# A change to a kernel

A Trainium2 kernel in raw Bass. Each change is traced through the code before it is run; then its result is given, and at the end why.

## The inputs

From the reference program:

~~~python
D_MODEL = 1024
BATCH = 1
SEQ = 256
DEPTH = 1
HEAD_DIM = 64
DIL_PAIRS = ((128, 1), (512, 4), (2048, 16))
DIL_HEADS_PER_GROUP = 4
DIL_HEADS = DIL_HEADS_PER_GROUP * len(DIL_PAIRS)
DIL_WIDTH = DIL_HEADS * HEAD_DIM
DIL_OUT_WIDTH = DIL_HEADS_PER_GROUP * HEAD_DIM
SWA_WINDOW = 128
SWA_Q_HEADS = 8
SWA_KV_HEADS = 2
SWA_Q_WIDTH = SWA_Q_HEADS * HEAD_DIM
SWA_KV_WIDTH = SWA_KV_HEADS * HEAD_DIM
ROPE_THETA = 500000.0
ROPE_DIM = HEAD_DIM // 4
D_FF = 4 * D_MODEL
BLOCK = 128
EPS = 1e-6
NEG = -1e30
IN_SIZES = (DIL_WIDTH, DIL_WIDTH, DIL_WIDTH, SWA_Q_WIDTH, SWA_KV_WIDTH, SWA_KV_WIDTH, D_MODEL, D_MODEL)
IN_WIDTH = sum(IN_SIZES)
DEPTH_2 = 2
MIX_WIDTH = D_MODEL
DIFF_WIDTH = MIX_WIDTH // 2
DIFF_HEADS = DIFF_WIDTH // (2 * HEAD_DIM)
SWA_WIDTH = MIX_WIDTH - DIFF_WIDTH
SWA_Q_HEADS_2 = SWA_WIDTH // HEAD_DIM
SWA_GROUP = SWA_Q_HEADS_2 // SWA_KV_HEADS
WINDOW = 128
D_FF_2 = ((8 * D_MODEL // 3 + 127) // 128) * 128
ROPE_THETA_2 = 10000.0
LN_EPS = 1e-5
def setup_inputs(seed=0):
    out = dict(first_inputs(seed))
    for name, value in second_inputs(seed + 1).items():
        if name != "x":
            out[name + "_2"] = value
    return out
def setup_inputs(seed=0):
    import zlib
    import numpy as np
    out = dict(_drawn_inputs(seed))
    spreads = {}
    factors = {'ln1_g': 8.0,
     'q_norm_a': 8.0,
     'k_norm_a': 8.0,
     'q_norm_b': 8.0,
     'k_norm_b': 8.0,
     'sinks': 64.0,
     'ln2_g': 9.488,
     'diff_lambda_2': 2.891,
     'diff_subln_g_2': 8.0,
     'swa_sink_2': 64.0}
    for name, (base, spread) in spreads.items():
        noise = np.random.default_rng([zlib.crc32(name.encode()), seed]).standard_normal(out[name].shape)
        drawn = base * np.exp(spread * noise) if base else spread * noise
        out[name] = __import__('jax').numpy.asarray(drawn.astype(out[name].dtype))
    for name, factor in factors.items():
        out[name] = (out[name] * factor).astype(out[name].dtype)
    return out
~~~

## The kernel

This version passes the check below. Parts that the changes do not touch are left out, as marked.

~~~python
import math
from contextlib import ExitStack
import numpy as np
import concourse.bass as bass
from concourse import mybir
P = 128
# ... lines 7 to 12 stand in the diff
DIL_W = 768
DIL_G, DIL_SLOTS = 3, 4
V1, QB1, KB1, VB1, QKV1 = 2 * DIL_W, 3 * DIL_W, 3 * DIL_W + 512, 3 * DIL_W + 640, 3 * DIL_W + 768
FF1 = 4 * DM
N2 = 2304
DK2, DV2, SQ2, SK2, SV2 = 512, 1024, 1536, 2048, 2176
FF2 = 2816
LAYERS = 2
KV = 2
ALPHA = (2.0 * LAYERS) ** 0.25
EPS1, EPS2 = 1e-6, 1e-5
LAMBDA_INIT = [0.8 - 0.6 * math.exp(-0.3 * l) for l in range(LAYERS)]
# ... lines 25 to 34 left out
BW = 512
UB = 4 * BW
# ... lines 37 to 48 left out
FFN_S = FF2 // FFN_H
# ... lines 50 to 52 left out
U_MLP = U_WOUT1 + 4
# ... lines 54 to 57 left out
L_UNITS = L_FFN2 + 3 * FFN_S
U_ALL = U_LAYER + LAYERS * L_UNITS
UNITS = 16
XT1 = 3
# ... lines 62 to 64 left out
XT_BANKS, XT_BANKS_MIX = (4, 5, 6, 7), (6, 7, 2, 3)
# ... lines 66 to 72 left out
DIFF_SCORES = {9 + 2 * j: HALF + 2 * j for j in range(4)}
DIFF_TURNS = {13 + 2 * j: HALF + 2 * j for j in range(4)}
DIFF_OUTS = {15 + 2 * j: HALF + 2 * j for j in range(4)}
ATT_HI = {0: 6, 2: 7, 4: 8, 6: 9, 8: 10, 10: 11, 16: 12, 17: 13, 19: 14}
# ... lines 77 to 82 stand in the diff
def mlp_down(s):
    return U_MLP + (4 * s + 4 if s < MLP_S - 1 else 4 * s + 2)
def up_index(g):
    return g - 1 if g < MLP_S else g - 2 - (g - MLP_S) // FFN_S
# ... lines 87 to 94 left out
FIRST_RING, RING = (0, 1, 2, 3, 4), (2, 3, 5, 6, 0, 1)
SLOT_OF = [FIRST_RING[u % 5] if u < U_MLP else RING[(u - U_MLP) % 6] for u in range(U_ALL)]
def earlier(u):
    return max((v for v in range(u) if SLOT_OF[v] == SLOT_OF[u]), default=None)
def turn_of(u):
    return sum(SLOT_OF[v] == SLOT_OF[u] for v in range(u + 1))
# ... lines 101 to 109 left out
def build(nc, x, positions, ln1_g, w_in, q_norm_a, k_norm_a, q_norm_b, k_norm_b, sinks, w_branch_a,
# ... lines 111 to 125 left out
    out_r = out[0].rearrange("(t p) n -> p t n", p=P)
    ctx = ExitStack()
    with ctx:
# ... lines 129 to 132 left out
        def sem(name):
            return ctx.enter_context(nc.semaphore(name))
        KB = 1024
# ... lines 136 to 146 left out
        wlo = [sb(f"wlo{j}", [P, UB], F32R, at=a) for j, a in enumerate(raw_at)]
        whi = [sb(f"whi{j}", [P, UB], F32R, at=a) for j, a in enumerate(hi_at)]
        xres = sb("xres", [P, TT, DM], at=at_xres)
        xt_both = sb("xt_both", [P, 2, KD, TOK], F32R, at=at_xt)
        xt_hi, xt_lo = xt_both[:, 0], xt_both[:, 1]
        ht_hi = [sb(f"ht_hi{j}", [P, BW // P, TOK], F32R, at=a) for j, a in enumerate((at_ht, at_spare))]
        ht_lo = [sb(f"ht_lo{j}", [P, BW // P, TOK], F32R, at=a + 4 * KB) for j, a in enumerate((at_ht, at_spare))]
        ln_g = sb("ln_g", [P, DM], at=at_ln)
        ln_b = sb("ln_b", [P, DM], at=at_ln + 4 * KB)
# ... lines 156 to 167 left out
        squares = sb("squares", [P, TT, DM], at=at_att)
        cent = sb("cent", [P, TT, DM], at=at_att + 16 * KB)
# ... lines 170 to 185 left out
        def little(name, shape, dt=F32):
            at = where[0]
            where[0] += -(-math.prod(shape[1:]) * (2 if dt == BF16 else 4) // 32) * 32
            assert where[0] <= at_xres
            return sb(name, shape, dt, at)
        mask = little("mask", [P, 6, TOK], BF16)
        ident = little("ident", [P, P])
# ... lines 193 to 201 left out
        cosb = little("cosb", [P, TT, ROPES])
        sinb = little("sinb", [P, TT, ROPES])
        half = little("half", [P, 24])
        ssum = little("ssum", [P, 24])
# ... lines 206 to 211 stand in the diff
        g_cols = little("g_cols", [P, KD])
        top = little("top", [P, 4, 2])
        ntop = little("ntop", [P, 4, 2])
        nsink = little("nsink", [P, 4, 2])
        scratch = little("scratch", [P, 1])
# ... lines 217 to 220 left out
        sink2 = little("sink2", [P, LAYERS, 8])
        neg_sink2 = little("neg_sink2", [P, LAYERS, 8])
        dlam = little("dlam", [P, LAYERS, 4, HD])
        dprod = little("dprod", [P, LAYERS, 2, HD])
        dsum = little("dsum", [P, LAYERS, 2])
        dexp = little("dexp", [P, LAYERS, 2])
        lam = little("lam", [P, LAYERS])
        one_lam = little("one_lam", [P, LAYERS, 2])
        subg = little("subg", [P, LAYERS, 2 * HD])
        dss = little("dss", [P, TT * 4])
        drs = little("drs", [P, TT * 4])
        mixed = proj1[:, :, DM:2 * DM]
        mix_b = proj1[:, :, 2 * DM:3 * DM]
        ps = ctx.enter_context(nc.psum_tensor("ps", [P, 8, BW], F32))
# ... lines 235 to 245 left out
        used = sem("used")
        x_loaded = [sem(f"x_loaded{t}") for t in range(TT)]
        const_loaded = sem("const_loaded")
        g_loaded = sem("g_loaded")
# ... lines 250 to 259 left out
        xt_src = sem("xt_src")
# ... lines 261 to 292 left out
        branch_tile0 = sem("branch_tile0")
        ht_hi_done = sem("ht_hi_done")
        ht_lo_done = sem("ht_lo_done")
        res_ready = sem("res_ready")
        mean_ready = sem("mean_ready")
# ... lines 298 to 303 stand in the diff
        def load(sp, u, dst, src):
            if EARLIER[u] is not None:
                sp.wait_ge(used, EARLIER[u] + 1)
            sp.dma_start(dst, src).then_inc(loaded[SLOT_OF[u]], 32)
        def rows_of(u, k=4):
            return raw[SLOT_OF[u]][:, :].rearrange("p (k n) -> p k n", k=k)
# ... lines 310 to 312 left out
        def load_rows(sp, u, src):
            load(sp, u, rows_of(u, 2), src)
        def load_columns(sp, u, w, col):
            load(sp, u, rows_of(u, KD), w[:, :, col:col + BW // 2])
        def load_ffn_in(sp, u, w, s):
# ... lines 318 to 321 left out
            for j in range(2):
                if EARLIER[u + j] is not None:
                    sp.wait_ge(used, EARLIER[u + j] + 1)
                for c in range(2):
                    sp.dma_start(rows_of(u + j)[:, :, c * FFN_H:(c + 1) * FFN_H],
                                 w[:, 4 * j:4 * j + 4, c * FF2 + s * FFN_H:c * FF2 + (s + 1) * FFN_H]
                                 ).then_inc(loaded[SLOT_OF[u + j]], 16)
        def load_branch_b(sp, u, j):
            if EARLIER[u] is not None:
                sp.wait_ge(used, EARLIER[u] + 1)
            for r in range(KV):
                sp.dma_start(rows_of(u, 2)[r * HD:(r + 1) * HD, :, :],
                             wb_r[r, :, 2 * j:2 * j + 2, :]).then_inc(loaded[SLOT_OF[u]], 16)
        def load_window_rows(sp, u, l, col):
            if EARLIER[u] is not None:
                sp.wait_ge(used, EARLIER[u] + 1)
            for r in range(KV):
                row = BW + r * 4 * HD
                sp.dma_start(rows_of(u)[r * HD:(r + 1) * HD, :, :],
                             w_out_2[l, row:row + 4 * HD, col:col + BW].rearrange("(g d) n -> d g n", d=HD)
                             ).then_inc(loaded[SLOT_OF[u]], 16)
        def load_ln(sp, n, l, j):
            if j == 1:
                sp.wait_ge(o_ready, UNITS * (l + 2))
            sp.wait_ge(xt_src, 4 * n + 4)
            sp.dma_start(ln_g[:, :], ln_g_2[l, j, :].partition_broadcast(P)).then_inc(g_loaded, 16)
            sp.dma_start(ln_b[:, :], ln_b_2[l, j, :].partition_broadcast(P)).then_inc(g_loaded, 16)
# ... lines 349 to 361 left out
        def _(sp):
            sp.dma_start(xres[:, 0, :], x_r[:, 0, :]).then_inc(x_loaded[0], 16)
            sp.dma_start(g_rows[:, :], ln1_g[0, :].rearrange("(k p) -> k p", p=P)).then_inc(g_rows_loaded, 16)
            for u in range(2):
                sp.dma_start(rows_of(u)[:, 0:2, :], w_in_r[:, 4 * u:4 * u + 2, 0:BW]).then_inc(half_loaded[u], 16)
                sp.dma_start(rows_of(u)[:, 2:4, :], w_in_r[:, 4 * u + 2:4 * u + 4, 0:BW]).then_inc(loaded[SLOT_OF[u]], 32)
            sp.dma_start(xres[:, 1, :], x_r[:, 1, :]).then_inc(x_loaded[1], 16)
# ... lines 369 to 375 left out
            sp.dma_start(ln_g[:, :], ln2_g[0, :].partition_broadcast(P)).then_inc(g_loaded, 16)
            for s in range(MLP_S):
                if s == 1:
                    sp.wait_ge(xt_src, 8)
# ... lines 380 to 389 left out
            for l in range(LAYERS):
                u, n = U_LAYER + L_UNITS * l, XT1 + 4 * l
# ... lines 392 to 395 left out
                load_strip(sp, u + L_PROJ + P_DK, w_in2_r[l], DK2)
                load_strip(sp, u + L_PROJ + P_DV, w_in2_r[l], DV2)
                for h in range(2):
                    load_window_rows(sp, u + L_WOUT + h, l, h * BW)
# ... lines 400 to 411 stand in the diff
                cols, k = slice(b * BW, (b + 1) * BW), 4 * (u % 2) + b
                m = act.activation(whi[j][:, cols], raw[j][:, cols], ACT.Copy, scale=g_cols[:, k:k + 1])
            return m
        def scaled_lo(dve, u, blocks):
            j = SLOT_OF[u]
            for b in blocks:
                cols, k = slice(b * BW, (b + 1) * BW), 4 * (u % 2) + b
                m = dve.scalar_tensor_tensor(wlo[j][:, cols], raw[j][:, cols], g_cols[:, k:k + 1],
                                             whi[j][:, cols].bitcast(F32), ALU.mult, ALU.subtract)
            return m
        def half_split_hi(act, u, h):
            act.wait_ge(half_loaded[u] if h == 0 else loaded[SLOT_OF[u]], 16 if h == 0 else 32)
# ... lines 424 to 427 left out
        def split_hi(act, u):
            j = SLOT_OF[u]
# ... lines 430 to 433 left out
            act.activation(whi[j][:, :], raw[j][:, :], ACT.Copy).then_inc(hi_done, 1)
        def split_lo(dve, u):
            j = SLOT_OF[u]
# ... lines 437 to 440 left out
            dve.tensor_tensor(wlo[j][:, :], raw[j][:, :], whi[j][:, :].bitcast(F32), ALU.subtract).then_inc(lo_done, 1)
        def split_lo_half(dve, u, h):
            j, part = SLOT_OF[u], slice(h * UB // 2, (h + 1) * UB // 2)
# ... lines 444 to 446 left out
            else:
                m = dve.tensor_tensor(wlo[j][:, part], raw[j][:, part], whi[j][:, part].bitcast(F32), ALU.subtract)
# ... lines 449 to 451 left out
        def rotate(eng, x1, x2, cos, sin, t1, t2, t3, t4):
# ... lines 453 to 456 left out
            eng.drain()
            eng.tensor_tensor(x1, t1, t2, ALU.subtract)
            return eng.tensor_tensor(x2, t3, t4, ALU.add)
        def rsqrt(pool, dst, src, scale, eps, done):
            pool.tensor_scalar(dst, src, scale, eps, ALU.mult, ALU.add)
            pool.drain()
            pool.tensor_tensor(dst, dst, half[:, 0:dst.shape[-1]], ALU.pow).then_inc(done, 1)
        def norm_pool(pool, q):
            for t in range(TT):
                pool.wait_ge(var_ready, 2 * q + t + 1)
                rsqrt(pool, lrs[:, t:t + 1], mv[:, t, 1:2], 1.0 / DM, EPS2 / ALPHA ** 2, lrs_ready)
        def rms_pool(pool, i):
            for t in range(TT):
                pool.wait_ge(rms_sum, 2 * i + t + 1)
                rsqrt(pool, lrs[:, t:t + 1], mv[:, t, 1:2], 1.0 / DM, EPS1, rms_rstd)
        @block.gpsimd
        def _(pool):
            pool.memset(ident[:, :], 0.0)
            pool.drain()
            pool.affine_select(out=ident[:, :], in_=ident[:, :], compare_op=ALU.not_equal, fill=1.0,
                               base=0, pattern=[[-1, P]], channel_multiplier=1).then_inc(ident_ready, 1)
            pool.memset(half[:, :], -0.5)
            pool.memset(one_lam[:, :, :], 1.0)
            pool.wait_ge(hi_done, 2)
            with nc.allow_non_contiguous_dma(reason="positions, one to a partition"):
                pool.dma_start(pos_i[:, 0, :], positions.rearrange("a (t p) -> p (a t)", p=P)).then_inc(const_loaded, 16)
                pool.dma_start(pos_i[:, 1, :], positions_2.rearrange("a (t p) -> p (a t)", p=P)).then_inc(const_loaded, 16)
            for j, g in enumerate((q_norm_a, k_norm_a, q_norm_b, k_norm_b)):
                pool.dma_start(gain[:, j, :], g[0, :].partition_broadcast(P)).then_inc(const_loaded, 16)
# ... lines 486 to 489 left out
            for j, f in enumerate(INV_FREQ):
# ... lines 491 to 493 left out
            pool.drain()
            rms_pool(pool, 0)
            pool.drain()
            pool.tensor_scalar(hrs[:, :], lrs[:, :], 0.5, None, ALU.mult).then_inc(half_rstd, 1)
# ... lines 498 to 504 left out
            pool.drain().then_inc(mask_pool, 1)
            for i, (heads, _) in enumerate(NORMS):
                pool.wait_ge(head_ss, i + 1)
                rsqrt(pool, rstd[:, 0:heads], ssum[:, 0:heads], 1.0 / HD, EPS1, head_rstd)
            for s in range(S1_GATES, S1):
                pool.wait_ge(proj_out, 2 * s + 2)
                g = gates[:, :, (s - S1_GATES) * BW:(s - S1_GATES + 1) * BW]
                pool.tensor_scalar(g, g, 0.5, 0.5, ALU.mult, ALU.add).then_inc(gate_half, 1)
            rms_pool(pool, 1)
            for l in range(LAYERS):
                q = 3 * l
                norm_pool(pool, q)
                for j in range(HALF):
# ... lines 518 to 524 stand in the diff
                for p in range(at, at + n):
                    if p % KD == KD - 1:
                        reads.setdefault(i + 1, []).append((S1_SOLID + p // (2 * KD), p // KD % 2))
                at += n
            assert at == 2 * KD * (S1 - S1_SOLID)
            return reads
        def xt_bank(banks, t, b, m):
            return ps[:, banks[2 * t + b], 0:m * P].rearrange("p (k n) -> p k n", k=m)
        def xt_act(act, n, tiles=KD, toks=range(TT), banks=XT_BANKS, halves=range(2)):
            for t in toks:
                for b in halves:
                    m = min(4, tiles - 4 * b)
                    act.wait_ge(xt_tr, 4 * n + 2 * t + b + 1)
                    act.activation(xt_hi[:, 4 * b:4 * b + m, t * P:(t + 1) * P], xt_bank(banks, t, b, m),
# ... lines 539 to 541 left out
        def read_strip(act, done, parts, banks, func, scale):
            act.wait_ge(used, done)
            for t in range(TT):
                for col, width, dst in parts:
                    src, d = ps[:, banks[t], col:col + width], dst(t)
                    if len(d.shape) == 3:
                        src = src.rearrange("p (g d) -> p g d", d=HD)
                    m = act.activation(d, src, func, scale=scale[:, t:t + 1])
# ... lines 550 to 572 left out
        def read_gate_tile(act, s, t):
# ... lines 574 to 576 left out
            else:
                act.wait_ge(used, 2 * s + 2)
            act.activation(gates[:, t, c:c + BW], ps[:, t, :], ACT.Tanh, scale=hrs[:, t:t + 1]).then_inc(proj_out, 1)
# ... lines 580 to 595 left out
        def pair_place(a, u):
            h, t = unit1(u)
            tok = slice(t * P, (t + 1) * P)
# ... lines 599 to 603 left out
        def exps(act, u):
            act.wait_ge(top_ready, u + 1)
            i, e = u % 4, ebuf1[u % 3]
            if u < HALF:
                w = width_of(u)
                act.activation(e[:, 0:w], e[:, 0:w], ACT.Exp, bias=ntop[:, i, 0:1],
                               accum_out=den[:, i, 0:1]).then_inc(e_ready, 1)
                return
            w = width_of(u) // KV
            for r in range(KV):
                o = act.activation(e[:, r * w:(r + 1) * w], e[:, r * w:(r + 1) * w], ACT.Exp,
                                   bias=ntop[:, i, r:r + 1], accum_out=den[:, i, r:r + 1])
            o.then_inc(e_ready, 1)
            g = unit1(u)[0]
            for r in range(KV):
                o = act.activation(esink[:, i, r:r + 1], sink1[:, g + 4 * r:g + 4 * r + 1], ACT.Exp,
                                   bias=ntop[:, i, r:r + 1])
# ... lines 621 to 627 left out
        def pair_act(act, u):
            act.wait_ge(o_ready, u + 2)
            dst, src = pair_place(0, u)
            act.activation(dst, src, ACT.Copy).then_inc(pair_hi, 1)
# ... lines 632 to 644 left out
        def layer_exps(act, l, f):
            act.wait_ge(top_ready, UNITS * (l + 1) + f + 1)
            i, e = f % 4, ebuf_of(f)
            for r in range(KV):
                if f < HALF:
                    n, src = TOK + 1, e[:, r, 0:TOK + 1]
                else:
                    n, src = TOK, layer_set(f)[:, r, :]
# ... lines 653 to 667 left out
        def layer_out_act(act, l, f):
            act.wait_ge(o_ready, UNITS * (l + 1) + f - f % 2 + 2)
            act.activation(rope[:, f % 4, 0:2 * HD], out_place(f), ACT.Square,
                           accum_out=dss[:, f - HALF:f - HALF + 1]).then_inc(o_act, 1)
# ... lines 672 to 678 left out
        def read_diff_v(act, l, u, t):
            if t == 0:
                act.wait_ge(dv_tile, l + 1)
            else:
                act.wait_ge(used, u + L_PROJ + P_ALL)
# ... lines 684 to 688 left out
        def head_square(act, i):
# ... lines 690 to 692 left out
            act.drain()
            act.activation(square1[:, 0:heads * HD], proj1[:, i % 2, col:col + heads * HD], ACT.Square).then_inc(head_sq, 1)
        def rms_act(act, i, toks=range(TT)):
            for t in toks:
                if i > 0:
                    act.wait_ge(res_ready, t + 1)
                act.activation(normed[:, t, :], xres[:, t, :], ACT.Square,
                               accum_out=mv[:, t, 1:2]).then_inc(rms_sum, 1)
        def norm_act(act, q, t):
# ... lines 702 to 707 stand in the diff
                act.wait_ge(used, u + 1)
                act.activation(hid_a[:, t, 0:w], ps[:, t, 0:w], ACT.Silu if ffn else ACT.Relu).then_inc(hid_act, 1)
        def ht_act(act, g, ffn):
            k = (FFN_H if ffn else BW) // P
            for t in range(TT):
                act.wait_ge(hid_tr, hid_turns(g) + t + 1)
                act.activation(ht_hi[0][:, 0:k, t * P:(t + 1) * P],
# ... lines 715 to 719 left out
        def ffn_act(act, u, g, f, after):
            for j in range(2):
                split_hi(act, u + ffn_up(1) + j)
            act.activation(scratch[:, :], ident[:, 0:1], ACT.Silu)
# ... lines 724 to 726 left out
            for s in range(1, FFN_S - 1):
# ... lines 728 to 732 left out
                act.activation(ht_hi[s % 2][:, 0:2, :], hidden2, ACT.Copy).then_inc(ht_hi_done, 2)
# ... lines 734 to 738 left out
            for k in range(2):
                act.wait_ge(hid_ready, 2 * (g + e) + k + 1)
                act.activation(ht_hi[e % 2][:, k, :], hidden2[:, k, :], ACT.Copy).then_inc(ht_hi_done, 1)
        @block.scalar
        def _(act):
# ... lines 744 to 826 left out
            for l in range(LAYERS):
# ... lines 828 to 870 left out
                        split_hi(act, u + L_PROJ + ATT_HI[i])
                heads_act(act, n + 2, 1)
                for t in range(TT):
                    norm_act(act, 3 * l + 1, t)
                    xt_act(act, n + 3, toks=(t,), banks=XT_BANKS_MIX)
# ... lines 876 to 883 stand in the diff
                for b in halves:
                    m = min(4, tiles - 4 * b)
                    ks, tok = slice(4 * b, 4 * b + m), slice(t * P, (t + 1) * P)
                    dve.wait_ge(xt_hi_done, 4 * n + 2 * t + b + 1)
                    dve.tensor_tensor(xt_lo[:, ks, tok], xt_bank(banks, t, b, m),
                                      xt_hi[:, ks, tok].bitcast(F32), ALU.subtract).then_inc(xt_lo_done, 1)
        def maxima(dve, u):
# ... lines 891 to 894 left out
            if u < HALF:
                w = width_of(u)
                n = w // DIL_G
                dve.tensor_tensor_reduce(e[:, 0:w].rearrange("p (g n) -> p g n", g=DIL_G),
                                         s[:, 0:DIL_G * TOK].rearrange("p (g n) -> p g n", g=DIL_G)[:, :, 0:n],
                                         mask[:, 0:DIL_G, TOK - n:TOK], SCALE, -3e38, ALU.add, ALU.max, top[:, i, 0:1])
                dve.drain()
# ... lines 902 to 905 left out
            for r in range(KV):
                c = r * BW + u % 2 * TOK
                dve.tensor_tensor_reduce(e[:, r * w:(r + 1) * w], s[:, c:c + w], mask[:, 3, TOK - w:TOK],
                                         SCALE, -3e38, ALU.add, ALU.max, top[:, i, r:r + 1])
            dve.drain()
            dve.scalar_tensor_tensor(ntop[:, i, :], top[:, i, :], -1.0, nsink[:, i, :], ALU.mult, ALU.min).then_inc(top_ready, 1)
        def probs(dve, u):
            i, w, e = u % 4, width_of(u), ebuf1[u % 3]
            if u < HALF:
                dve.wait_ge(e_ready, u + 1)
                dve.reciprocal(rden[:, i, 0:1], den[:, i, 0:1])
                dve.drain()
# ... lines 918 to 921 left out
            dve.drain()
            dve.reciprocal(rden[:, i, :], den[:, i, :])
            dve.drain()
# ... lines 925 to 928 left out
        def pair_dve(dve, u):
            dve.wait_ge(pair_hi, u // 2 + 1)
            dst, src = pair_place(1, u)
            dve.tensor_tensor(dst, src, pair_place(0, u)[0].bitcast(F32), ALU.subtract).then_inc(o_out, 2)
        def rotate_out(dve, l, part, t, bank, ready):
# ... lines 934 to 938 left out
            dve.wait_ge(*ready)
            dve.drain()
            dve.tensor_tensor(t1.rearrange("p (h d) -> p h d", d=HD), x, c, ALU.mult)
            dve.tensor_tensor(t2.rearrange("p (h d) -> p h d", d=HD), x, s, ALU.mult).then_inc(rope_read, 1)
            dve.drain()
# ... lines 944 to 954 left out
        def rope_tables2(dve):
            for j, scale in enumerate((SCALE, 1.0)):
                for h in range(2):
                    cols = slice(h * ROPE2, (h + 1) * ROPE2)
# ... lines 959 to 961 left out
        def layer_max(dve, l, f):
# ... lines 963 to 965 left out
            if f < HALF:
# ... lines 967 to 972 left out
                dve.drain()
# ... lines 974 to 978 left out
        def layer_probs(dve, l, f):
# ... lines 980 to 982 left out
            dve.drain()
# ... lines 984 to 986 left out
            else:
                dve.tensor_scalar(e[:, 1, 0:TOK], e[:, 1, 0:TOK], rden[:, i, 1:2], lam[:, l:l + 1], ALU.mult, ALU.mult)
                dve.drain()
# ... lines 990 to 996 left out
        def sub_norm(dve, l, f):
# ... lines 998 to 1001 left out
            if h == 3:
                dve.drain().then_inc(xt_src, 2)
        def heads_dve(dve, n, t):
            tok = slice(t * P, (t + 1) * P)
            dve.wait_ge(xt_hi_done, 4 * n + 2 * t + 2)
            dve.tensor_tensor(ot_lo[:, 0:4, tok], ps[:, 2 + t, :].rearrange("p (k n) -> p k n", k=4),
                              ot_hi[:, 0:4, tok].bitcast(F32), ALU.subtract).then_inc(xt_lo_done, 2)
        def sum_squares(dve, i):
            heads = NORMS[i][0]
            dve.wait_ge(head_sq, i + 1)
            dve.tensor_reduce(ssum[:, 0:heads], square1[:, 0:heads * HD].rearrange("p (h d) -> p h d", d=HD),
                              AX.X, ALU.add).then_inc(head_ss, 1)
        def norm_heads(dve, i):
# ... lines 1015 to 1019 left out
            dve.drain()
# ... lines 1021 to 1026 left out
            dve.drain()
# ... lines 1028 to 1032 left out
        def rms_dve(dve, i, toks=range(TT)):
            dve.wait_ge(g_loaded, 16)
            for t in toks:
                dve.wait_ge(rms_rstd, 2 * i + t + 1)
                for h in range(2):
                    cols = slice(h * BW, (h + 1) * BW)
                    dve.scalar_tensor_tensor(normed[:, t, cols], xres[:, t, cols], lrs[:, t:t + 1], ln_g[:, cols],
                                             ALU.mult, ALU.mult).then_inc(xt_src, 1)
# ... lines 1041 to 1046 left out
        def ht_dve(dve, g, ffn):
            k = (FFN_H if ffn else BW) // P
            for t in range(TT):
                tok = slice(t * P, (t + 1) * P)
                dve.wait_ge(ht_hi_done, 2 * g + t + 1)
                dve.tensor_tensor(ht_lo[0][:, 0:k, tok], ps[:, HID_BANKS[t], 0:k * P].rearrange("p (k n) -> p k n", k=k),
                                  ht_hi[0][:, 0:k, tok].bitcast(F32), ALU.subtract).then_inc(ht_lo_done, 1)
# ... lines 1054 to 1061 left out
        def ffn_dve(dve, u, g, after):
# ... lines 1063 to 1067 left out
            for s in range(1, FFN_S - 1):
                split_lo(dve, u + ffn_up(s + 1))
                dve.wait_ge(used, u + ffn_up(s) + 1)
                up_sum(dve, 0, 0, 2).then_inc(up_read, 1)
                split_lo(dve, u + ffn_up(s + 1) + 1)
                dve.wait_ge(used, u + ffn_up(s) + 2)
                up_sum(dve, 1, 0, 2).then_inc(up_read, 1)
                dve.drain()
# ... lines 1076 to 1083 left out
            dve.wait_ge(used, u + ffn_up(e) + 1)
# ... lines 1085 to 1087 left out
            for k in range(2):
                cols = slice(k * TOK, (k + 1) * TOK)
                if k == 0:
                    dve.wait_ge(up_tile, g // FFN_S + 1)
                else:
                    dve.wait_ge(used, u + ffn_up(e) + 2)
                m = up_sum(dve, 1, k, 1)
                if k == 1:
                    m.then_inc(up_read, 1)
                dve.drain()
                dve.wait_ge(hid_act, hid_acts(g + e) + 2)
                dve.tensor_tensor(hid_b[:, 1, cols], hid_a[:, 1, cols], hid_b[:, 0, cols], ALU.mult).then_inc(hid_ready, 1)
# ... lines 1100 to 1106 stand in the diff
                    dve.wait_ge(used, u + 1)
                elif t == 1 and not ffn:
                    dve.wait_ge(used, u)
                else:
                    dve.wait_ge(y_done, y + 2 * t + h + 1)
                dve.scalar_tensor_tensor(xs, src, (0.5 if ffn else 1.0) / ALPHA, xs, ALU.mult, ALU.add,
                                         accum_out=sums[:, t, h:h + 1])
            def mean(t):
                dve.drain()
                dve.tensor_scalar(nmean[:, t:t + 1], sums[:, t, 0:1], sums[:, t, 1:2], -1.0 / DM,
                                  ALU.add, ALU.mult).then_inc(mean_ready, 1)
                dve.drain()
            def centre(t):
                dve.scalar_tensor_tensor(cent[:, t, :], xres[:, t, :], nmean[:, t:t + 1], ln_g[:, :], ALU.add, ALU.mult)
            def scale(t):
                dve.drain()
                dve.wait_ge(lrs_ready, 2 * q + t + 1)
                for h in range(2):
                    cols = slice(h * BW, (h + 1) * BW)
                    dve.scalar_tensor_tensor(xres[:, t, cols], cent[:, t, cols], lrs[:, t:t + 1], ln_b[:, cols],
                                             ALU.mult, ALU.add).then_inc(xt_src, 1)
            banks = XT_BANKS if ffn else XT_BANKS_MIX
            add(0, 0)
            add(0, 1)
            mean(0)
            dve.wait_ge(g_loaded, 16 + 32 * (q + 1))
            centre(0)
            scale(0)
# ... lines 1135 to 1148 stand in the diff
            dve.tensor_copy(pos_f[:, :, :], pos_i[:, :, :])
            dve.drain()
            for t in range(TT):
                for b, (a, z) in enumerate(((0, ROPE1), (ROPE1, ROPES))):
                    dve.tensor_scalar(ang[:, t, a:z], inv[:, a:z], pos_f[:, b, t:t + 1], None, ALU.mult)
            dve.drain()
            dve.tensor_scalar(turns[:, :, :], ang[:, :, :], 1.0 / (2 * math.pi), ROUND, ALU.mult, ALU.add)
            dve.drain()
            dve.tensor_scalar(turns[:, :, :], turns[:, :, :], ROUND, None, ALU.subtract)
            for c in TWO_PI:
                dve.drain()
                dve.scalar_tensor_tensor(ang[:, :, :], turns[:, :, :], -c, ang[:, :, :], ALU.mult, ALU.add)
            dve.drain()
            dve.tensor_scalar(ang[:, :, :], ang[:, :, :], PI_LOW, -PI_LOW, ALU.min, ALU.max)
            dve.drain()
            dve.scalar_tensor_tensor(part[:, :, :], ang[:, :, :], -1.0, ang[:, :, :], ALU.mult, ALU.min)
            dve.drain()
            dve.tensor_scalar(part[:, :, :], part[:, :, :], math.pi / 2, None, ALU.add).then_inc(ang_ready, 1)
        def stride_masks(dve):
            for b, bits in enumerate((3, 15)):
                dve.tensor_scalar(dist4[:, b, :], dist[:, :], bits, None, ALU.bitwise_and)
            dve.drain()
# ... lines 1171 to 1175 left out
        def lambdas_sums(dve):
            dve.tensor_tensor(dprod[:, :, :, :], dlam[:, :, 0:4:2, :], dlam[:, :, 1:4:2, :], ALU.mult)
            dve.drain()
            dve.tensor_reduce(dsum[:, :, :], dprod[:, :, :, :], AX.X, ALU.add).then_inc(lam_sum, 1)
        def lambdas(dve):
            dve.wait_ge(lam_exp, 1)
            for l, init in enumerate(LAMBDA_INIT):
                dve.scalar_tensor_tensor(lam[:, l:l + 1], dexp[:, l, 0:1], init, dexp[:, l, 1:2], ALU.add, ALU.subtract)
                dve.tensor_scalar(subg[:, l, :], subg[:, l, :], 1.0 - init, None, ALU.mult)
            dve.drain()
            dve.tensor_copy(one_lam[:, :, 1:2], lam[:, :].unsqueeze(2))
        @block.vector
        def _(dve):
            dve.wait_ge(g_turned, 1)
            dve.tensor_copy(g_cols[:, :], ps[:, 0, 0:KD]).then_inc(g_ready, 1)
            dve.drain()
# ... lines 1192 to 1238 left out
            dve.drain().then_inc(xt_src, 4)
            dve.wait_ge(gate_half, S1 - S1_GATES)
            dve.wait_ge(used, U_BRANCH + 1)
# ... lines 1242 to 1245 left out
            for t in range(TT):
                if t == 0:
                    dve.wait_ge(branch_tile0, 1)
                else:
                    split_lo(dve, U_WOUT1 + 1)
                    xt_dve(dve, 1, toks=(0,))
                    dve.wait_ge(used, U_BRANCH + 3)
                dve.tensor_tensor(mix_b[:, t, :], ps[:, 4 + 2 * t:6 + 2 * t, :].rearrange("p b n -> p (b n)"),
                                  gates[:, t, DM:2 * DM], ALU.mult)
                dve.drain()
                dve.tensor_tensor(mixed[:, t, :], mixed[:, t, :], mix_b[:, t, :], ALU.add).then_inc(xt_src, 2)
# ... lines 1257 to 1259 left out
            def add_branches(t, h, done):
                cols = slice(h * BW, (h + 1) * BW)
# ... lines 1262 to 1267 left out
            add_branches(0, 1, (y_done, 1)).then_inc(res_ready, 1)
            rms_dve(dve, 1, (0,))
            split_lo(dve, mlp_up(0) + 1)
            add_branches(1, 1, (used, U_WOUT1 + 4)).then_inc(res_ready, 1)
# ... lines 1272 to 1281 left out
            for s in range(1, MLP_S):
                for j in range(2):
                    if s < MLP_S - 1:
                        split_lo(dve, mlp_up(s + 1) + j)
                    dve.wait_ge(used, mlp_up(s) + j + 1)
                    up_sum(dve, j, 0, 2).then_inc(up_read, 1)
                    dve.drain()
# ... lines 1289 to 1295 left out
            for t in range(TT):
                for h in range(2):
                    cols = slice(h * BW, (h + 1) * BW)
                    if t == h == 1:
                        dve.wait_ge(used, U_LAYER)
                    else:
                        dve.wait_ge(y_done, 1 + 2 * t + h + 1)
                    dve.tensor_tensor(xres[:, t, cols], xres[:, t, cols], ps[:, 4 + 2 * t + h, :],
                                      ALU.add).then_inc(xt_src, 1)
            xt_dve(dve, XT1)
            for l in range(LAYERS):
                u, g, n, q = U_LAYER + L_UNITS * l, MLP_S + 2 * FFN_S * l, XT1 + 4 * l, 3 * l
                y, last = 4 + 8 * l, l == LAYERS - 1
# ... lines 1309 to 1316 left out
                rotate_out(dve, l, P_SKV, 1, 7, (used, u + L_PROJ + P_DQ))
                split_lo(dve, u + L_PROJ + 5)
                for i in range(STEPS + 2):
                    if i == HEADS_0 + 1:
                        heads_dve(dve, n + 2, 0)
                    if i in ATT_ROPES:
                        part, t = ATT_ROPES[i]
                        rotate_out(dve, l, part, t, t, (rope_tile, 4 * l + (3 if part == P_DQ else 4)) if t == 0 else
                                   (used, u + L_PROJ + part + 2))
# ... lines 1326 to 1344 left out
                        for j in range(2):
                            sub_norm(dve, l, DIFF_OUTS[i - 1] + j)
                    if i in ATT_LO and i != AHEAD and i not in DIFF_SCORES:
                        split_lo_half(dve, u + L_PROJ + ATT_LO[i][0], ATT_LO[i][1])
                split_lo_half(dve, u + L_FFN2 + 1, 1)
# ... lines 1350 to 1356 stand in the diff
            o, tok = ps[:, bank, 0:width], slice(t * P, (t + 1) * P)
            pe.matmul(o, hi[:, k, tok], block_of(whi, u, b, width), start=start, stop=False)
            pe.matmul(o, hi[:, k, tok], block_of(wlo, u, b, width), start=False, stop=False)
            return pe.matmul(o, lo[:, k, tok], block_of(whi, u, b, width), start=False, stop=stop)
        def strip_block(pe, u, k, banks, width=BW):
# ... lines 1362 to 1365 left out
            for t in range(TT):
                m = tile_mm(pe, xt_hi, xt_lo, k, v, b, t, banks[t], k == 0, k == KD - 1, width)
            if b == n - 1:
                m.then_inc(used, 1)
        def strip(pe, u, banks, width=BW, between=None, at=2):
            for k in range(KD):
                strip_block(pe, u, k, banks, width)
                if between is not None and k == at:
                    between()
        def pair(par):
            return (2 * par, 2 * par + 1)
        def xt_half_pe(pe, n, t, b, src, tiles=KD, banks=XT_BANKS):
            if n == 0:
                pe.wait_ge(x_loaded[t], 16)
            else:
                pe.wait_ge(xt_src, 4 * n + 2 * t + b + 1)
            for i, k in enumerate(range(4 * b, min(4 * b + 4, tiles))):
                m = pe.transpose(ps[:, banks[2 * t + b], i * P:(i + 1) * P], src[:, t, k * P:(k + 1) * P], ident[:, :])
            m.then_inc(xt_tr, 1)
        def first_tile(pe, n, u, t, bank, before_last=None):
            o, tok = ps[:, bank, :], slice(t * P, (t + 1) * P)
# ... lines 1387 to 1393 left out
            for k in range(KD):
# ... lines 1395 to 1399 left out
                if t == TT - 1 and k % 4 == 3:
                    m.then_inc(used, 1)
            return m
        def pairs_of_first_tile(pe, q, what):
            o, tok, u = ps[:, 0, :], slice(0, P), q // 2
# ... lines 1405 to 1432 left out
        def first_strip(pe, n, src, u, turned=1, banks=XT_BANKS, tile=None):
# ... lines 1434 to 1440 left out
        def tiles_strip(pe, u, bank0, late):
            for t in range(TT):
                for k in range(KD):
# ... lines 1444 to 1448 left out
                    if t == 1 and k % 4 == 3:
                        m.then_inc(used, 1)
                if t == 0:
                    m.then_inc(y_done, 1)
# ... lines 1453 to 1510 left out
        def gate_piece(pe, p):
# ... lines 1512 to 1517 left out
            if t == 1 and k % 4 == 3:
                m.then_inc(used, 1)
            if t == 0 and k == KD - 1:
                m.then_inc(gate_tile, 1)
        def branch_a_piece(pe, p):
# ... lines 1523 to 1530 left out
            if p == 7:
                m.then_inc(used, 1)
# ... lines 1533 to 1619 left out
        def strip_piece(pe, l, u, p):
# ... lines 1621 to 1635 left out
            if t == 1 and k % 4 == 3:
                m.then_inc(used, 1)
            if t == 0 and k == KD - 1:
                m.then_inc(dv_tile if part == 2 else rope_tile, 1)
        def wout_piece(pe, l, v, h, k0, t, k, start):
# ... lines 1641 to 1649 left out
            if t == 1 and k == 3:
                m.then_inc(used, 1)
            return m
        def heads_pe(pe, n, t, l):
            pe.wait_ge(xt_src, 4 * n + 2 * t + 2)
# ... lines 1655 to 1663 left out
        def up_unit(pe, u, j, tiles):
            o, w = lambda k: ps[:, UP_BANKS[j] + k, :], SLOT_OF[u]
            block = lambda b, k: slice(b * BW // 2 + k * P, b * BW // 2 + (k + 1) * P)
            pe.wait_ge(hi_done, u + 1)
            for k in tiles:
                for b in range(KD):
                    pe.matmul(o(k).rearrange("p (j n) -> p j n", j=2), whi[w][:, block(b, k)], xt_both[:, :, b, :],
                              start=b == 0, stop=False)
            pe.wait_ge(lo_done, u + 1)
            for k in tiles:
                for b in range(KD):
                    m = pe.matmul(o(k)[:, 0:TOK], wlo[w][:, block(b, k)], xt_hi[:, b, :], start=False, stop=b == KD - 1)
            return m
        def up_chunk(pe, u, g, first=None, tile=False):
            for j in range(2):
                if first is not None and j == 1:
                    for t in range(TT):
                        hid_tile_pe(pe, g - 1, t, first)
# ... lines 1682 to 1688 left out
                m.then_inc(used, 1)
        def down_tile(pe, u, k, h, t, first, last, kh, par):
            return tile_mm(pe, ht_hi[par], ht_lo[par], kh, u, 2 * k + h, t, 4 + 2 * t + h, first, last)
        def down(pe, units, g, par, first=False):
            pe.wait_ge(ht_lo_done, 2 * g + 2)
            for i, u in enumerate(units):
                pe.wait_ge(lo_done, u + 1)
                for k in range(2):
                    for h in range(2):
# ... lines 1698 to 1703 stand in the diff
            for s in range(1, e):
                up_chunk(pe, u + ffn_up(s), g + s, True if s == 1 else None)
                down(pe, (u + ffn_down(s - 1),), g + s - 1, 1 - s % 2, s == 1)
            par = e % 2
            up_chunk(pe, u + ffn_up(e), g + e, tile=True)
            before, end = u + ffn_down(e - 1), u + ffn_down(e)
            pe.wait_ge(lo_done, before + 1)
            pe.wait_ge(ht_lo_done, 2 * (g + e - 1) + 2)
            for t in range(TT):
                for k in range(2):
                    for h in range(2):
                        m = down_tile(pe, before, k, h, t, False, False, k, 1 - par)
                if t == 0:
                    pe.wait_ge(lo_done, end + 1)
                    pe.wait_ge(ht_lo_done, 2 * (g + e) + 2)
# ... lines 1719 to 1726 stand in the diff
        @block.tensor
        def _(pe):
            pe.wait_ge(ident_ready, 1)
            for _ in range(12):
                pe.transpose(ps[:, 3, 0:P], ident[:, :], ident[:, :])
            pe.wait_ge(g_rows_loaded, 16)
            pe.transpose(ps[:, 0, 0:KD], g_rows[:, :], ident[0:KD, 0:KD]).then_inc(g_turned, 1)
            for b in range(2):
                xt_half_pe(pe, 0, 0, b, xres)
            for _ in range(6):
                pe.transpose(ps[:, 3, 0:P], ident[:, :], ident[:, :])
# ... lines 1738 to 1773 left out
            for t in range(TT):
                pe.wait_ge(o_out, HALF + 4 * (t + 1))
                for j in range(2):
# ... lines 1777 to 1783 left out
                    if t == 1:
                        m.then_inc(used, 1)
# ... lines 1786 to 1799 left out
            for t in range(TT):
                pe.wait_ge(ht_lo_done, 2 * e + 2)
                for h in range(2):
                    for k in range(4):
# ... lines 1804 to 1806 left out
                        if t == h == 1 and k % 2 == 1:
                            m.then_inc(used, 1)
                    if t == 0 or h == 0:
                        m.then_inc(y_done, 1)
            for l in range(LAYERS):
# ... lines 1812 to 1816 left out
                for t in range(TT):
                    for k in range(KD):
                        m = tile_mm(pe, xt_hi, xt_lo, k, v, k, t, 6 + t, k == 0, k == KD - 1, 2 * KV * HD)
                    m.then_inc(rope_tile if t == 0 else used, 1)
# ... lines 1821 to 1859 left out
                for t in range(TT):
                    pe.wait_ge(xt_lo_done, 4 * (n + 2) + 2 * t + 2)
                    for h in range(2):
# ... lines 1863 to 1866 left out
                        if t == 0:
                            m.then_inc(y_done, 1)
# ... lines 1869 to 1889 left out
~~~

## The check

Each version is built for the chip and then run in the instruction-level simulator with its race detector on. The run must end, and the outputs must be finite and agree with the reference within bounds. A version can fail by a data race, a semaphore race, a deadlock, NaN or inf, wrong values, a read of memory that it has not written, or a refusal by the build. The simulator fills memory that was never written with NaN and refuses most reads of bytes that still belong to an earlier tile. The race detector takes semaphore waits and drains, with what follows from them, as order. Queue order serves between TensorE's matmuls and transposes, except in the row-tile case below; on another engine it does not order a compute instruction's write after an earlier compute instruction's read, whatever the distance. It also counts as data races, when nothing orders them, two engines on one PSUM bank and 32-partition quadrant, reads included; two matmuls from different row tiles of one tiling mode into one bank and quadrant; and two Pool instructions in which different Q7 cores both read or both write the same 16 partitions, the cores being counted from each operand's start partition. A wait on an engine's compute instruction covers its earlier compute instructions. Most reads of SBUF or PSUM bytes last written under another tensor's name are refused, padding included.

## Change 1, to the kernel above

~~~diff
--- before.py
+++ after.py
@@ -7,6 +7,8 @@
 TOK = 256
 TT = TOK // P
 DM = 1024
+ROOT_DM = 32
+assert ROOT_DM ** 2 == DM
 KD = DM // P
 HD = 64
 N1 = 5120
@@ -77,6 +79,8 @@
 ATT_LO = {0: (6, 0), 1: (6, 1), 2: (7, 0), 3: (7, 1), 6: (8, 0), 7: (8, 1), 8: (9, 0), 11: (9, 1), 13: (10, 0), 15: (10, 1),
           16: (11, 0), 17: (11, 1), 18: (12, 0), 19: (12, 1), 20: (13, 0), 21: (13, 1), 24: (14, 0)}
 AHEAD = 6
+LAST_PIECES = ((0, slice(0, BW)), (0, slice(BW, DM)), (1, slice(0, BW)), (1, slice(BW, DM - BW // 2)),
+               (1, slice(DM - BW // 2, DM)))
 ATT_ROPES = {0: (P_DQ, 0), 2: (P_DQ, 1), 4: (P_DK, 0), 6: (P_DK, 1)}
 def mlp_up(s):
     return U_MLP + (4 * s - 2 if s else 0)
@@ -206,6 +210,8 @@
         rstd = little("rstd", [P, 24])
         sums = little("sums", [P, TT, 2])
         nmean = little("nmean", [P, TT])
+        nmean_root = little("nmean_root", [P, TT])
+        quarter = little("quarter", [P, 4])
         mv = little("mv", [P, TT, 2])
         lrs = little("lrs", [P, TT])
         hrs = little("hrs", [P, TT])
@@ -298,6 +304,8 @@
         var_ready = sem("var_ready")
         lrs_ready = sem("lrs_ready")
         stored = sem("stored")
+        last_quarter = sem("last_quarter")
+        rows_out = sem("rows_out")
         up_tile = sem("up_tile")
         up_read = sem("up_read")
         y_done = sem("y_done")
@@ -400,12 +408,10 @@
                 for h in range(2):
                     load(sp, u + L_WOUT + 2 + h, rows_of(u + L_WOUT + 2 + h), w_out2_r[l][:, 0:4, h * BW:(h + 1) * BW])
                 load_ffn(sp, u + L_FFN2, 1, l, n + 3)
-            for t in range(TT):
-                for h in range(2):
-                    cols = slice(h * BW, (h + 1) * BW)
-                    sp.wait_ge(xt_src, 4 * (XT1 + 4 * LAYERS) + 2 * t + h + 1)
-                    sp.dma_start(out_r[:, t, cols], xres[:, t, cols]).then_inc(stored, 16)
-            sp.wait_ge(stored, 32 * TT)
+            for i, (t, cols) in enumerate(LAST_PIECES):
+                sp.wait_ge(rows_out, i + 1)
+                sp.dma_start(out_r[:, t, cols], xres[:, t, cols]).then_inc(stored, 16)
+            sp.wait_ge(stored, 16 * len(LAST_PIECES))
         def scaled_hi(act, u, blocks):
             j = SLOT_OF[u]
             for b in blocks:
@@ -518,7 +524,11 @@
                     pool.wait_ge(o_act, UNITS * l + HALF + j + 1)
                     rsqrt(pool, drs[:, j:j + 1], dss[:, j:j + 1], 1.0 / (2 * HD), EPS2, drs_ready)
                 norm_pool(pool, q + 1)
-                norm_pool(pool, q + 2)
+                if l < LAYERS - 1:
+                    norm_pool(pool, q + 2)
+            for t in range(TT):
+                pool.wait_ge(var_ready, 2 * (3 * LAYERS - 1) + t + 1)
+                pool.tensor_scalar(lrs[:, t:t + 1], mv[:, t, 1:2], EPS2 / ALPHA ** 2, -0.5, ALU.add, ALU.pow).then_inc(lrs_ready, 1)
         def gate_reads():
             reads, at = {}, 3 * QK1_FILL
             for i, n in enumerate(GATE_FILL):
@@ -702,6 +712,10 @@
             act.wait_ge(mean_ready, 2 * q + t + 1)
             act.activation(squares[:, t, :], xres[:, t, :], ACT.Square, bias=nmean[:, t:t + 1],
                            accum_out=mv[:, t, 1:2]).then_inc(var_ready, 1)
+        def last_norm_act(act, q, t):
+            act.wait_ge(mean_ready, 2 * q + t + 1)
+            act.activation(squares[:, t, :], xres[:, t, :], ACT.Square, bias=nmean_root[:, t:t + 1], scale=1.0 / ROOT_DM,
+                           accum_out=mv[:, t, 1:2]).then_inc(var_ready, 1)
         def hidden_act(act, g, u, ffn):
             w = FFN_H if ffn else BW
             for t in range(TT):
@@ -876,8 +890,10 @@
                 last = l == LAYERS - 1
                 ffn_act(act, u + L_FFN2, g + FFN_S, 2 * l + 1, () if last else (u + L_UNITS, u + L_UNITS + 1))
                 for t in range(TT):
-                    norm_act(act, 3 * l + 2, t)
-                    if not last:
+                    if last:
+                        last_norm_act(act, 3 * l + 2, t)
+                    else:
+                        norm_act(act, 3 * l + 2, t)
                         xt_act(act, n + 4, toks=(t,))
         def xt_dve(dve, n, tiles=KD, toks=range(TT), banks=XT_BANKS, halves=range(2)):
             for t in toks:
@@ -1100,7 +1116,7 @@
                 ht_rest(dve, g + e, e % 2, k, 1, hidden2[:, k:k + 1, :], k + 1, 1)
             for v in after[1:]:
                 split_lo_half(dve, v, 1)
-        def norm_dve(dve, q, n, y, u, ffn, last=False):
+        def norm_dve(dve, q, n, y, u, ffn):
             def add(t, h):
                 xs, src = xres[:, t, h * BW:(h + 1) * BW], ps[:, 4 + 2 * t + h if ffn else 4 * h + t, :]
                 if t == h == 1:
@@ -1135,14 +1151,47 @@
             add(1, 0)
             add(1, 1)
             mean(1)
-            if not last:
-                xt_dve(dve, n, toks=(0,), banks=banks, halves=(0,))
+            xt_dve(dve, n, toks=(0,), banks=banks, halves=(0,))
             centre(1)
-            if not last:
-                xt_dve(dve, n, toks=(0,), banks=banks, halves=(1,))
+            xt_dve(dve, n, toks=(0,), banks=banks, halves=(1,))
             scale(1)
-            if not last:
-                xt_dve(dve, n, toks=(1,), banks=banks)
+            xt_dve(dve, n, toks=(1,), banks=banks)
+        def last_norm_dve(dve, q, y, u):
+            def add(t, a, z, total, *ready):
+                xs, src = xres[:, t, a:z], ps[:, 4 + 2 * t + a // BW, a % BW:a % BW + z - a]
+                dve.wait_ge(*ready)
+                dve.scalar_tensor_tensor(xs, src, 0.5 / ALPHA, xs, ALU.mult, ALU.add, accum_out=total)
+            def mean(t, first, second):
+                dve.drain()
+                dve.tensor_scalar(nmean_root[:, t:t + 1], first, second, -1.0 / (DM * ROOT_DM),
+                                  ALU.add, ALU.mult).then_inc(mean_ready, 1)
+                dve.tensor_scalar(nmean[:, t:t + 1], first, second, -1.0 / DM, ALU.add, ALU.mult)
+                dve.drain()
+            def centre(t):
+                return dve.scalar_tensor_tensor(cent[:, t, :], xres[:, t, :], nmean[:, t:t + 1], ln_g[:, :], ALU.add, ALU.mult)
+            def scale(t, cols):
+                dve.scalar_tensor_tensor(xres[:, t, cols], cent[:, t, cols], lrs[:, t:t + 1], ln_b[:, cols],
+                                         ALU.mult, ALU.add).then_inc(rows_out, 1)
+            add(0, 0, BW, sums[:, 0, 0:1], y_done, y + 1)
+            add(0, BW, DM, sums[:, 0, 1:2], y_done, y + 2)
+            mean(0, sums[:, 0, 0:1], sums[:, 0, 1:2])
+            dve.wait_ge(g_loaded, 16 + 32 * (q + 1))
+            centre(0)
+            dve.drain()
+            dve.wait_ge(lrs_ready, 2 * q + 1)
+            for t, cols in LAST_PIECES[:2]:
+                scale(t, cols)
+            add(1, 0, BW, quarter[:, 0:1], y_done, y + 3)
+            add(1, BW, DM - BW // 2, quarter[:, 1:2], last_quarter, 1)
+            dve.drain()
+            dve.tensor_tensor(quarter[:, 2:3], quarter[:, 0:1], quarter[:, 1:2], ALU.add)
+            add(1, DM - BW // 2, DM, quarter[:, 3:4], used, u + 1)
+            mean(1, quarter[:, 2:3], quarter[:, 3:4])
+            centre(1)
+            dve.drain()
+            dve.wait_ge(lrs_ready, 2 * q + 2)
+            for i, (t, cols) in enumerate(LAST_PIECES[2:]):
+                scale(t, cols)
         def angles(dve):
             dve.wait_ge(consts_set, 1)
             dve.wait_ge(const_loaded, 16 * 10)
@@ -1350,7 +1399,10 @@
                 heads_dve(dve, n + 2, 1)
                 norm_dve(dve, q + 1, n + 3, y + 3, u + L_FFN2 - 1, False)
                 ffn_dve(dve, u + L_FFN2, g + FFN_S, () if last else (u + L_UNITS, u + L_UNITS + 1))
-                norm_dve(dve, q + 2, n + 4, y + 5, u + L_UNITS - 1, True, last)
+                if last:
+                    last_norm_dve(dve, q + 2, y + 5, u + L_UNITS - 1)
+                else:
+                    norm_dve(dve, q + 2, n + 4, y + 5, u + L_UNITS - 1, True)
         def block_of(w, u, b, width=BW):
             return w[SLOT_OF[u]][:, b * width:(b + 1) * width]
         def tile_mm(pe, hi, lo, k, u, b, t, bank, start, stop, width=BW):
@@ -1698,6 +1750,16 @@
                         for t in range(TT):
                             m = down_tile(pe, u, k, h, t, first and i == k == 0, False, 2 * i + k, par)
                 m.then_inc(used, 1)
+        def last_columns(pe, u, par):
+            for q in range(2):
+                o = ps[:, 7, q * BW // 2:(q + 1) * BW // 2]
+                for k in range(2):
+                    a, tok = (2 * k + 1) * BW + q * BW // 2, slice(P, TOK)
+                    hi, lo = (w[SLOT_OF[u]][:, a:a + BW // 2] for w in (whi, wlo))
+                    pe.matmul(o, ht_hi[par][:, k, tok], hi, start=False, stop=False)
+                    pe.matmul(o, ht_hi[par][:, k, tok], lo, start=False, stop=False)
+                    m = pe.matmul(o, ht_lo[par][:, k, tok], hi, start=False, stop=k == 1)
+                m.then_inc(last_quarter if q == 0 else used, 1)
         def ffn_pe(pe, u, g, f, n, late=None, banks=XT_BANKS):
             e = FFN_S - 1
             first_strip(pe, n, xres, u, banks=banks)
@@ -1719,8 +1781,11 @@
                 else:
                     m.then_inc(used, 1)
                 for h in range(2):
+                    if t == h == 1 and late is None:
+                        last_columns(pe, end, par)
+                        break
                     for k in range(2):
-                        if t == h == k == 1 and late is not None:
+                        if t == h == k == 1:
                             late()
                         m = down_tile(pe, end, k, h, t, False, k == 1, k, par)
                     m.then_inc(used if t == h == 1 else y_done, 1)
~~~

### Trace

1. Inventory, in diff order.
- Constants: `ROOT_DM = 32` with an assert (32 ** 2 = 1024). `LAST_PIECES` has five pieces, two for t=0 and three for t=1.
- SBUF: `nmean_root` [P, 2] and `quarter` [P, 4], both fp32.
- Semaphores: `last_quarter`, `rows_out`.
- SP: the final stores wait on `rows_out`, and `stored` ends at 80.
- Pool: the last norm uses one `tensor_scalar` with add then pow.
- ScalarE: `last_norm_act` squares with scale 1/32 and bias `nmean_root`.
- VectorE: `norm_dve` loses `last`, and `last_norm_dve` is new.
- TensorE: `last_columns` splits the last bank-7 group into two column halves. `ffn_pe` calls it when `late is None`.

2. Space. `little` rounds to 32 bytes: `nmean_root` takes 8 bytes, rounded to 32, and `quarter` takes 16, rounded to 32. Growth is 64 bytes per partition. The total sits behind left-out lines, so it cannot be formed.

3. Is the variance the same number? ScalarE computes func(scale * in + bias), so each element is (x/32 - mean/32)^2. `nmean_root` is (s0 + s1) * -1/(1024*32), which is -mean/32. The accumulated sum over 1024 elements is then the sum of (x - mean)^2 over 1024, the variance. Pool adds `EPS2 / ALPHA ** 2` and raises to -0.5. The old path multiplied by 1/DM, added the same eps, and used `half` = -0.5. The values agree.

4. Semaphore counts for q = 5. `norm_pool` now skips only q + 2 of the last layer. The new Pool loop waits for `var_ready` 2*5+t+1 = 11, 12. ScalarE waits for `mean_ready` 11, 12 and increments `var_ready`. VectorE waits for `lrs_ready` 11, 12. Each mean increments `mean_ready` once and each Pool instruction increments `lrs_ready` once. The counts match. The one Pool operation reads `mv`, which is covered by `var_ready`, and touches no PSUM.

5. Does the early `mean_ready` increment expose a half-written `nmean`? It sits on the `nmean_root` write, and ScalarE reads only `nmean_root`. VectorE reads `nmean` in `centre` after the `dve.drain()` that closes `mean`. That is ordered.

6. Is `xres` overwritten while ScalarE still squares it? `scale(0, ...)` writes `xres[:, 0, ...]` after `dve.wait_ge(lrs_ready, 11)`. Pool raised that after `var_ready` 11, which follows the ScalarE read. VectorE's own `centre(0)` read is closed by `dve.drain()`, which also makes `cent` visible. The t=1 chain has the same shape with values 12.

7. Stores. `rows_out` reaches 1 and 2 for t=0, then 3, 4, 5 for t=1, all on VectorE in the order of `LAST_PIECES`. The column ranges 0:512, 512:1024, 0:512, 512:768, 768:1024 cover both rows once. SP's store of piece i waits for i+1. `stored` gets 5*16 = 80, and the final wait is 16*5. No later write touches a piece of `xres` once its store is released, so nothing races a store.

8. `quarter`. Column 0 comes from the bank-6 add and column 1 from the first bank-7 half. A drain follows, then column 2 = column 0 + column 1. Column 3 comes from the last add, and `mean` starts with a drain before reading columns 2 and 3. Every column is written before it is read. The row sum is complete.

9. Arithmetic of `last_columns`. The old call for h=1 used block 2k+1 of 512 columns: for k=0 columns 512:1024, for k=1 columns 1536:2048. The new `a` is (2k+1)*512 + 256q, giving 512, 1536 for q=0 and 768, 1792 for q=1, each 256 wide. Output is bank 7, columns 0:256 then 256:512, tokens 128:256. All use `start=False`, so none of them starts the sums of bank 7 anew. The products hi*hi, hi*lo and lo*hi are all present, and the values are right.

10. `y_done` and `used`. t=0 gives y_done for h=0 and h=1, and t=1 gives one for h=0. VectorE waits y+1, y+2, y+3 with the same base as the old `y + 2 * t + h + 1`. The last `used` comes from q=1, matching `used, u + 1`. `last_quarter` is incremented once if only the last layer has `late` None. The call sites are left out, though the old test `late is not None` shows both kinds existed. No deadlock shows here.

11. What does VectorE read when `last_quarter` is 1? `add(1, BW, DM - BW // 2, quarter[:, 1:2], last_quarter, 1)` has t=1, a=512, z=768, so `src` is `ps[:, 4 + 2 + 1, 0:256]`: bank 7, all 128 partitions. TensorE increments `last_quarter` on the third matmul of k=1 in q=0. It then goes straight on to q=1, whose six matmuls write `ps[:, 7, 256:512]`, also on all 128 partitions.

12. Is there any order between that read and those six matmuls? Between q=0 and q=1 TensorE waits on nothing. VectorE waits for `last_quarter` 1 before its read, and only the next add waits for `used` u+1. The read therefore follows q=0 but is unordered against q=1. The columns are disjoint, but the Trainium skill's PSUM page says collisions go by bank and 32-partition quadrant, disjoint columns included, and that the chip neither stalls nor arbitrates. All four quadrants of bank 7 are shared.

13. Could an earlier drain or wait cover it? The waits in front of the read are `y_done` y+3, raised before `last_columns` starts, and `last_quarter`. VectorE's drains order only VectorE. The old code read bank 7 only after `used` u+1, once every matmul into it had finished; that order is gone for the first half.

14. The other adds: bank 4 after y+1, bank 5 after y+2, bank 6 after y+3. Each of these `y_done` increments is on the last matmul into its own bank, and the printed code writes none of the three banks after that, so none meets a writer. The last add reads bank 7 columns 256:512 after `used`, which covers q=1.

15. Weighing. The count, value and store checks close. The bank-7 read against the q=1 matmuls has no ordering on any schedule, and it is the sole fault found. Left-out lines cannot insert a wait inside the fully printed `last_columns`. The forecast is that the race detector reports a PSUM bank conflict between VectorE's read and TensorE's write in bank 7 at the end of the last layer.

Verdict before the run: it fails with a data race (chance of passing: 4 in 100).

### Result

The version was refused by the build.

~~~text
AssertionError: tensor_scalar on nc.gpsimd: op0=add and op1=pow must each be one of bypass, add, subtract, mult, max, min, is_equal, is_gt, is_ge, is_le, is_lt, the Pool engine's TENSOR_SCALAR op set (neuron-cc: NCC_IXCG966 "Instruction engine check failed (Pool)"; a bit-vector op pair is a Vector-engine-only form there, NCC_IBIR766). not_equal and the bit-vector ops run on nc.vector.tensor_scalar; divide, pow, mod and abs_max on neither engine's tensor_scalar
  line 1952, in kernel: build(nc, *args)
  line 478, in build: @block.gpsimd
  line 531, in _: pool.tensor_scalar(lrs[:, t:t + 1], mv[:, t, 1:2], EPS2 / ALPHA ** 2, -0.5, ALU.add, ALU.pow).then_inc(lrs_ready, 1)
~~~

## Why change 1 failed

Another version passed the same check. Against the failing version (the hunks that bear on the fault; 3 others are left out):

~~~diff
--- before.py
+++ after.py
@@ -212,6 +212,7 @@
         nmean = little("nmean", [P, TT])
         nmean_root = little("nmean_root", [P, TT])
         quarter = little("quarter", [P, 4])
+        eps2 = little("eps2", [P, 1])
         mv = little("mv", [P, TT, 2])
         lrs = little("lrs", [P, TT])
         hrs = little("hrs", [P, TT])
@@ -482,6 +482,7 @@
             pool.affine_select(out=ident[:, :], in_=ident[:, :], compare_op=ALU.not_equal, fill=1.0,
                                base=0, pattern=[[-1, P]], channel_multiplier=1).then_inc(ident_ready, 1)
             pool.memset(half[:, :], -0.5)
+            pool.memset(eps2[:, :], EPS2 / ALPHA ** 2)
             pool.memset(one_lam[:, :, :], 1.0)
             pool.wait_ge(hi_done, 2)
             with nc.allow_non_contiguous_dma(reason="positions, one to a partition"):
@@ -526,9 +527,6 @@
                 norm_pool(pool, q + 1)
                 if l < LAYERS - 1:
                     norm_pool(pool, q + 2)
-            for t in range(TT):
-                pool.wait_ge(var_ready, 2 * (3 * LAYERS - 1) + t + 1)
-                pool.tensor_scalar(lrs[:, t:t + 1], mv[:, t, 1:2], EPS2 / ALPHA ** 2, -0.5, ALU.add, ALU.pow).then_inc(lrs_ready, 1)
         def gate_reads():
             reads, at = {}, 3 * QK1_FILL
             for i, n in enumerate(GATE_FILL):
@@ -715,7 +713,9 @@
         def last_norm_act(act, q, t):
             act.wait_ge(mean_ready, 2 * q + t + 1)
             act.activation(squares[:, t, :], xres[:, t, :], ACT.Square, bias=nmean_root[:, t:t + 1], scale=1.0 / ROOT_DM,
-                           accum_out=mv[:, t, 1:2]).then_inc(var_ready, 1)
+                           accum_out=mv[:, t, 1:2])
+            act.drain()
+            act.activation(lrs[:, t:t + 1], mv[:, t, 1:2], ACT.Sqrt, bias=eps2[:, 0:1]).then_inc(var_ready, 1)
         def hidden_act(act, g, u, ffn):
             w = FFN_H if ffn else BW
             for t in range(TT):
@@ -889,6 +889,8 @@
                     xt_act(act, n + 3, toks=(t,), banks=XT_BANKS_MIX)
                 last = l == LAYERS - 1
                 ffn_act(act, u + L_FFN2, g + FFN_S, 2 * l + 1, () if last else (u + L_UNITS, u + L_UNITS + 1))
+                if last:
+                    act.activation(scratch[:, :], ident[:, 0:1], ACT.Sqrt)
                 for t in range(TT):
                     if last:
                         last_norm_act(act, 3 * l + 2, t)
@@ -1168,28 +1170,33 @@
                 dve.tensor_scalar(nmean[:, t:t + 1], first, second, -1.0 / DM, ALU.add, ALU.mult)
                 dve.drain()
             def centre(t):
-                return dve.scalar_tensor_tensor(cent[:, t, :], xres[:, t, :], nmean[:, t:t + 1], ln_g[:, :], ALU.add, ALU.mult)
+                dve.scalar_tensor_tensor(cent[:, t, :], xres[:, t, :], nmean[:, t:t + 1], ln_g[:, :], ALU.add, ALU.mult)
+            def factor(t):
+                dve.wait_ge(var_ready, 2 * q + t + 1)
+                m = dve.reciprocal(lrs[:, t:t + 1], lrs[:, t:t + 1])
+                dve.drain()
+                return m
             def scale(t, cols):
                 dve.scalar_tensor_tensor(xres[:, t, cols], cent[:, t, cols], lrs[:, t:t + 1], ln_b[:, cols],
                                          ALU.mult, ALU.add).then_inc(rows_out, 1)
-            add(0, 0, BW, sums[:, 0, 0:1], y_done, y + 1)
-            add(0, BW, DM, sums[:, 0, 1:2], y_done, y + 2)
+            add(0, 0, BW, ps[:, 4, :], sums[:, 0, 0:1], y_done, y + 1)
+            add(0, BW, DM, ps[:, 5, :], sums[:, 0, 1:2], y_done, y + 2)
             mean(0, sums[:, 0, 0:1], sums[:, 0, 1:2])
             dve.wait_ge(g_loaded, 16 + 32 * (q + 1))
             centre(0)
-            dve.drain()
-            dve.wait_ge(lrs_ready, 2 * q + 1)
+            factor(0)
             for t, cols in LAST_PIECES[:2]:
                 scale(t, cols)
-            add(1, 0, BW, quarter[:, 0:1], y_done, y + 3)
-            add(1, BW, DM - BW // 2, quarter[:, 1:2], last_quarter, 1)
+            add(1, 0, BW, ps[:, 6, :], quarter[:, 0:1], y_done, y + 3)
+            add(1, BW, DM - BW // 2, ps[:, 7, 0:BW // 2], quarter[:, 1:2], y_done, y + 4)
+            add(1, DM - BW // 2, DM, ps[:, 7, BW // 2:BW], quarter[:, 3:4], y_done, y + 4)
             dve.drain()
             dve.tensor_tensor(quarter[:, 2:3], quarter[:, 0:1], quarter[:, 1:2], ALU.add)
-            add(1, DM - BW // 2, DM, quarter[:, 3:4], used, u + 1)
+            add(1, DM - BW // 2, DM, ps[:, 0, 0:BW // 2], quarter[:, 3:4], used, u + 1)
             mean(1, quarter[:, 2:3], quarter[:, 3:4])
             centre(1)
             dve.drain()
-            dve.wait_ge(lrs_ready, 2 * q + 2)
+            factor(1)
             for i, (t, cols) in enumerate(LAST_PIECES[2:]):
                 scale(t, cols)
         def angles(dve):
~~~

The message names `pool.tensor_scalar(lrs[:, t:t + 1], mv[:, t, 1:2], EPS2 / ALPHA ** 2, -0.5, ALU.add, ALU.pow)`. The builder accepts only a fixed set of ops in a Pool `tensor_scalar`: bypass, add, subtract, mult, max, min and five comparisons. `ALU.add` is in it and `ALU.pow` is not; pow is refused in VectorE's `tensor_scalar` too. The assertion fires while the `@block.gpsimd` body is traced, so no semaphore or PSUM order was tested. This rule comes from the message.

The original kernel computes the same power in another form. `rsqrt` runs `pool.tensor_scalar(dst, src, scale, eps, ALU.mult, ALU.add)`, a drain, then `pool.tensor_tensor(dst, dst, half[:, 0:dst.shape[-1]], ALU.pow)`. The change fused these into one instruction and moved pow into the restricted one.

The repair removes the Pool loop. ScalarE takes `ACT.Sqrt` of `mv` with `bias=eps2[:, 0:1]`, where `eps2` is filled by a new memset, and VectorE's `factor` takes `dve.reciprocal`. A Sqrt on `scratch` is also issued ahead of the norm. The refused instruction is gone, so the cause is cured. The handshake moves with it: VectorE now waits on `var_ready`, not `lrs_ready`.

On a chip. The build refuses this version, so no program exists and nothing reaches a chip.

The trace in hindsight. Step 4 went wrong. It met the new instruction and closed it with "The one Pool operation reads `mv`, which is covered by `var_ready`, and touches no PSUM". Step 3 had checked only its arithmetic. Neither asked whether Pool's `tensor_scalar` may take `ALU.pow`. The printed `rsqrt` gave the warning: it keeps a whole tile `half` of -0.5 so that pow can run as `tensor_tensor`, though a scalar -0.5 would be shorter. It never puts pow in a `tensor_scalar`.

Step 15 called the bank-7 conflict "the sole fault found" and forecast it as the first failure, but a refusal at build comes before any race. The reasoning of steps 11 to 13 stands on the printed code and the PSUM rule: the read of `ps[:, 7, 0:256]` had no order against the q=1 matmuls. That conflict was not run. In the passing version VectorE reads both halves of bank 7 only after `y_done` y + 4, and its last add reads `ps[:, 0, 0:BW // 2]` after `used` u + 1. The TensorE side of that version is not printed, so that the last matmuls write bank 0 and no longer bank 7 is inferred.

To carry over. When a change fuses a two-instruction computation into one Pool `tensor_scalar`, check each ALU op against what that engine's instruction accepts before tracing order; a pow kept in `tensor_tensor` with a constant tile is a hint that the scalar form is refused.
